# A change to a kernel

A Trainium2 kernel in raw Bass. Each change is traced through the code before it is run; then its result is given, and at the end why.

## The inputs

From the reference program:

~~~python
D_MODEL = 2048
BATCH = 1
SEQ = 256
DEPTH = 2
N_MIXERS = 2
N_RET_LAYERS = (DEPTH + 1) // 2
N_MLA_LAYERS = DEPTH // 2
EPS = 1e-6
ROPE_BASE = 10000.0
BLOCK = 128
RET_HEADS = 8
RET_DK = D_MODEL // RET_HEADS
RET_DV = 2 * RET_DK
RET_WIDTH = RET_HEADS * RET_DV
RET_QK = RET_HEADS * RET_DK
RET_IN = 2 * RET_QK + 2 * RET_WIDTH
MLA_HEADS = 16
MLA_NOPE = 128
MLA_ROPE = 64
MLA_V = 128
MLA_Q_RANK = 512
MLA_KV_RANK = 512
MLA_WIDTH = MLA_HEADS * MLA_V
MLA_IN = MLA_Q_RANK + MLA_KV_RANK + MLA_ROPE + MLA_WIDTH
DEPTH_2 = 1
HEAD_DIM = 64
N_FOX_HEADS = 16
N_DIL_HEADS = 16
FOX_WIDTH = N_FOX_HEADS * HEAD_DIM
DIL_WIDTH = N_DIL_HEADS * HEAD_DIM
MIX_WIDTH = FOX_WIDTH + DIL_WIDTH
ROPE_THETA = 500000.0
ROPE_DIM = HEAD_DIM // 4
DILATED_PAIRS = ((128, 1), (512, 4), (2048, 16))
Q_BLOCK = 128
PEER_HEADS = 8
PEER_N_KEYS = 128
PEER_N_EXPERTS = PEER_N_KEYS * PEER_N_KEYS
PEER_KEY_DIM = 256
PEER_HALF = PEER_KEY_DIM // 2
PEER_TOPK = 16
PEER_TOKEN_BLOCK = 128
def setup_inputs(seed=0):
    out = dict(first_inputs(seed))
    for name, value in second_inputs(seed + 1).items():
        if name != "x":
            out[name + "_2"] = value
    return out
def setup_inputs(seed=0):
    import zlib
    import numpy as np
    out = dict(_drawn_inputs(seed))
    spreads = {}
    factors = {'ada_b': 3.973,
     'ret_gn_g': 4.089,
     'mla_q_norm_g': 8.0,
     'mla_kv_norm_g': 7.938,
     'fox_out_gain_2': 19.013,
     'dil_out_gain_2': 18.431,
     'ffn_norm_gain_2': 34.31,
     'final_norm_gain_2': 7.443}
    for name, (base, spread) in spreads.items():
        noise = np.random.default_rng([zlib.crc32(name.encode()), seed]).standard_normal(out[name].shape)
        drawn = base * np.exp(spread * noise) if base else spread * noise
        out[name] = jnp.asarray(drawn.astype(out[name].dtype))
    for name, factor in factors.items():
        out[name] = (out[name] * factor).astype(out[name].dtype)
    return out
~~~

## The kernel

This version passes the check below. Parts that the changes do not touch are left out, as marked.

~~~python
from contextlib import ExitStack
import numpy as np
import concourse.bass as bass
from concourse import mybir
from concourse.alu_op_type import AluOpType as ALU
F = mybir.dt.float32
FR = mybir.dt.float32r
I32 = mybir.dt.int32
U32 = mybir.dt.uint32
ACT = mybir.ActivationFunctionType
# ... lines 11 to 16 stand in the diff
C2 = 0.0019350051879882812
C3 = 3.0199157663e-07
MAGIC = 12582912.0
PI_IN = 3.1415925
K_ID, K_ONE, K_PM, K_PD, K_TRI = 0, 128, 256, 384, 512
# ... lines 22 to 29 stand in the diff
    pm = np.zeros((128, 128), np.float32)
    pd = np.zeros((128, 128), np.float32)
    for b in (0, 64):
# ... lines 33 to 46 left out
    t[:, K_CM:K_CM + 384] = both(k <= q, np.zeros((256, 256), np.float32))
    count = ((q - k <= 128) & (k <= q)).astype(int) + ((k <= q) & ((q - k) % 4 == 0)) + ((k <= q) & ((q - k) % 16 == 0))
    t[:, K_DM:K_DM + 384] = both(count > 0, np.log(np.maximum(count, 1)).astype(np.float32))
    inv = (500000.0 ** (-np.arange(0, 16, 2) / 16)).astype(np.float32)
    ang = np.arange(256, dtype=np.float32)[None, :] * inv[:, None]
    for b in (0, 8, 64, 72):
        t[b:b + 8, K_DC:K_DC + 256] = np.cos(ang.astype(np.float64))
        t[b:b + 8, K_DS:K_DS + 256] = np.sin(ang.astype(np.float64))
    for b in (16, 80):
        t[b:b + 48, K_DC:K_DC + 256] = 1.0
# ... lines 57 to 62 stand in the diff
    return t, dec.astype(np.float32).reshape(128, 2048)
class Sig:
    def __init__(self, sem, keys, step=1):
        self.sem, self.step, self.made = sem, step, 0
        self.place = {k: i + 1 for i, k in enumerate(keys)}
    def at(self, key):
        return self.sem, self.step * self.place[key]
    def to(self, key):
        self.made += 1
        assert self.place[key] == self.made, (key, self.made)
        return self.sem, self.step
# ... lines 74 to 76 left out
    def to(self):
        self.n += 1
        return self.sem, 1
    def at(self):
        return self.sem, self.n
def flat(x):
    return x.rearrange("p a b -> p (a b)")
def build(nc, A, out):
    ctx = ExitStack()
    with ctx:
        def sem(name):
            return ctx.enter_context(nc.semaphore(name))
        def sig(name, keys, step=1):
            return Sig(sem(name), keys, step)
        def dma_sig(name, keys=("all",)):
            return Sig(sem(name), keys, 16)
# ... lines 93 to 101 left out
        bank = [ps[:, i, :] for i in range(8)]
        def at(off, *shape, of=arena):
            n = int(np.prod(shape))
            (lo_, _), seg = next((k, v) for k, v in of.items() if k[0] <= off and off + n <= k[1])
            a = seg[:, off - lo_:off - lo_ + n]
            if len(shape) == 2:
                a = a.rearrange("p (a b) -> p a b", a=shape[0])
            if len(shape) == 3:
                a = a.rearrange("p (a b c) -> p a b c", a=shape[0], b=shape[1])
            return a
        KB = 256
        X = at(0, 2, D)
        HT = (at(16 * KB, 16, 256, of=arena_r), at(32 * KB, 16, 256, of=arena_r))
        RAWS = 48 * KB
        HLS = 80 * KB
        YG = 112 * KB
        GBA = at(144 * KB, D)
        GBB = at(152 * KB, D)
        W = 160 * KB
# ... lines 121 to 126 left out
        IDN = cst[:, K_ID:K_ID + 128]
# ... lines 128 to 135 left out
        LBO = small[0]
# ... lines 137 to 140 left out
        st = sm(64)
# ... lines 142 to 145 left out
        epsc = sm(1)
        SQ = sm(2, 4)
# ... lines 148 to 174 left out
        RT = [at(144 * KB + 512 + 512 * i, 512) for i in range(2)]
        OS = (at(16 * KB, 16, 256, of=arena_r), at(32 * KB, 16, 256, of=arena_r))
        DM, DC, DS = GBA[:, 0:384], GBA[:, 384:640], GBA[:, 640:896]
        O = at(YG, 2, D)
        FV, DV = at(YG + 4096, 2, 1024), at(YG + 6144, 2, 1024)
        FQ, FK, DQ, DK = (at(W + i * 2048, 8, 256) for i in range(4))
        RAW2 = [at(152 * KB, 512), at(144 * KB + 1408, 512)]
        RT2 = [at(152 * KB + 512 + 512 * i, 512) for i in range(2)]
        LF, LA, LM = (at(152 * KB + 1536 + 32 * i, 2, 16) for i in range(3))
        CTT, NCT = at(144 * KB + 896, 256), at(144 * KB + 1152, 256)
# ... lines 185 to 209 stand in the diff
        def rows(src, k0, nk, c, n):
            return src[k0:k0 + nk * 128, c:c + n].rearrange("(k p) n -> p k n", p=128)
        def unit(src, k0, c, n=512, nk=2):
            return lambda ap: [(ap[:, 0:nk * n].rearrange("p (k n) -> p k n", k=nk), rows(src, k0, nk, c, n))]
        ticks = []
        def addw(fns, n=1024):
            for fn in fns:
                plan.append(("w", n, fn, None))
                if ticks and sum(p[0] == "w" for p in plan) % 9 in (1, 3, 5, 7, 8):
                    plan.append(ticks.pop(0))
        def ada_entry(layer, g, u):
            return ("ada", 1024, unit(A["ada_w"][layer], u * 256, g * 512), (layer, g, u))
        def cols512(src, c, nu=8):
# ... lines 223 to 313 left out
        def acc_of(layer, g):
            j = turn_of(layer, g)
            return [GBB[:, j * 512 + h * 1024:(j + 1) * 512 + h * 1024] for h in range(2)] + [GBA[:, j * 512:(j + 1) * 512]]
        before = {}
# ... lines 318 to 321 left out
        for i, p in enumerate(plan):
            if p[0] == "ada" and p[3][0:2] not in first and p[3][2] == 7:
                nxt = next((w for w, e in enumerate(entry_of) if e > i), NW)
# ... lines 325 to 333 stand in the diff
        ada_v = sig("ada_v", ada_entries)
        ada_g = sig("ada_g", [i for i in ada_entries if plan[i][3][0:2] in first and plan[i][3][2] % 2])
        summed = sig("summed", groups)
# ... lines 337 to 398 left out
        hn_made = sig("hn_made", range(2))
        key_turned, key_copied = sig("key_turned", range(4)), sig("key_copied", range(4))
        query_copied = sig("query_copied", [(g, p) for g in range(4) for p in range(2)])
        quads = [(t, g) for t in range(2) for g in range(4)]
        sel_scored, sel_copied = sig("sel_scored", quads), sig("sel_copied", quads)
        sel_ranked = sig("sel_ranked", [(t, f) for t in range(2) for f in range(2)])
# ... lines 405 to 411 stand in the diff
        def bank_of_pair(x, p):
            return bank[BANK_OF[x, p]]
        def raw_of(w):
# ... lines 415 to 417 left out
            return parts[w % 4][0][:, 0:plan[entry_of[w]][1]]
        def lo_of(w):
            return parts[w % 4][1][:, 0:plan[entry_of[w]][1]]
# ... lines 421 to 428 stand in the diff
            for x, (name, n) in enumerate((("c", 16), ("norm_g", 32), ("attn_norm_gain_2", 16), ("ffn_norm_gain_2", 16),
                                           ("mla_q_norm_g", 4), ("mla_kv_norm_g", 4), ("fox_out_gain_2", 8),
                                           ("dil_out_gain_2", 8))):
                sp.dma_start(ROWA[r0:r0 + n, :], A[name].rearrange("a (n p) -> (a n) p", p=128)).then_inc(*d_rows.to(x))
                r0 += n
            sp.dma_start(ROWB[0:96, :], A["ada_b"].rearrange("a (n p) -> (a n) p", p=128)).then_inc(*d_rows.to(8))
            sp.dma_start(ROWB[96:128, :], A["ret_gn_g"].rearrange("a (n p) -> (a n) p", p=128)).then_inc(*d_rows.to(9))
            for i, (kind, n, fn, info) in enumerate(plan):
                if i >= 8:
                    o = i - 8
                    if plan[o][0] == "w":
                        sp.wait_ge(*lo_made.at(w_of[o]))
                    elif plan[o][0] == "ada":
                        sp.wait_ge(*ada_v.at(o))
                        if o in ada_g.place:
                            sp.wait_ge(*ada_g.at(o))
                    else:
# ... lines 446 to 451 stand in the diff
            sp.wait_ge(*d_out.at(1))
        def gpsimd(g):
            g.dma_start(X, A["x"][0].rearrange("(t p) d -> p t d", p=128)).then_inc(*d_x.to("all"))
            g.dma_start(PI.bitcast(I32), A["positions"][0].partition_broadcast(128)).then_inc(*d_pos.to("all"))
            g.dma_start(flat(DTAB), A["decay"]).then_inc(*d_dec.to("all"))
            g.dma_start(fb, A["forget_bias_2"][0].partition_broadcast(128)).then_inc(*d_fb.to("all"))
            steps = Chain(sem("pool_steps"))
            spare = GBA[:, 1024:1536]
            g.wait_ge(*cact_made.at(0))
            for i in ada_entries:
# ... lines 462 to 467 left out
                if u == 1:
# ... lines 469 to 471 left out
                    g.tensor_scalar(acc, w, cact[:, k:k + 1], None, ALU.mult).then_inc(*ada_g.to(i))
                else:
                    g.wait_ge(*ada_g.at(entry_of_ada[layer, gr, u - 2]))
                    g.wait_ge(*landed[i])
                    g.tensor_scalar(spare, w, cact[:, k:k + 1], None, ALU.mult).then_inc(*steps.to())
                    g.wait_ge(*steps.at())
                    g.tensor_tensor(acc, acc, spare, ALU.add).then_inc(*ada_g.to(i))
            g.wait_ge(*att_out.at(("M", 15)))
            g.wait_ge(*rotated.at(("M", 3)))
            g.dma_start(GBA, A["final_norm_g"].partition_broadcast(128)).then_inc(*d_fg.to("all"))
            g.wait_ge(*fin_scaled.at((3, 1)))
# ... lines 483 to 501 stand in the diff
                if w >= NW:
                    return
# ... lines 504 to 506 left out
                s.copy(hi_of(w), raw_of(w)).then_inc(*hi_made.to(w))
            def turn(x, p, scale, bias, dst):
# ... lines 509 to 524 left out
                s.copy(flat(dst[0][:, 2 * p:2 * p + 2, :]), T).then_inc(*turn_hi.to((x, p)))
            def norm(x, col):
                s.activation(st[:, col:col + 2], st[:, col:col + 2], ACT.Sqrt, bias=epsc).then_inc(*root.to(x))
                s.wait_ge(*rstd.at(x))
                for n in range(4):
                    sl = slice(n * 512, (n + 1) * 512)
                    s.activation(XN[:, 1, sl], X[:, 1, sl], ACT.Copy, scale=st[:, col + 1:col + 2]).then_inc(*scaled_a.to((x, n)))
            def project_out(x, w0, units):
                for n in range(4):
                    for u in range(units):
                        cast(w0 + n * units + u + 4)
                    for t in range(2):
# ... lines 537 to 539 left out
                        s.activation(SQJ[t], X[:, t, n * 512:(n + 1) * 512], ACT.Square, scale=float(D) ** -0.5,
                                     accum_out=SQ[:, t, n:n + 1]).then_inc(*out_sq.to((x, n, t)))
            def gate_copy(y, g):
                s.wait_ge(*gate_sum.at((y, g)))
                s.copy((GBA, GBB)[y][:, g * 512:(g + 1) * 512], bank[7]).then_inc(*gate_row.to((y, g)))
            def exps(x, i):
                L, j = LB[i % 2], i % 2
                for t, (c0, c1) in enumerate(halves2):
                    s.wait_ge(*maxed.at((x, i, t)))
                    s.activation(L[:, c0:c1], L[:, c0:c1], ACT.Exp, bias=mn[:, j, t:t + 1], scale=-1.0,
                                 accum_out=sums[:, j, t:t + 1]).then_inc(*expd.to((x, i, t)))
            def flip_copy(x, i):
# ... lines 552 to 554 left out
                s.copy(PTB[i % 2], bank[6][:, 0:384]).then_inc(*flip_copied.to((x, i)))
            s.wait_ge(*col_a.at(0))
            s.activation(cact, colA[:, 0:16], ACT.Silu).then_inc(*cact_made.to(0))
            s.wait_ge(*d_x.at("all"))
            s.wait_ge(*eps_set.at(0))
            s.wait_ge(*col_b.at(0))
            s.activation(XN[:, 0, :], X[:, 0, :], ACT.Square, scale=float(D) ** -0.5, accum_out=st[:, 0:1]).then_inc(*sq_a.to("N0"))
# ... lines 562 to 579 left out
            def v_copy(h):
                w = 21 if h == 0 else 24 * h + 15
                for t in range(2):
                    s.wait_ge(*(used_up if t else first_bank).at(w))
                    s.copy(VV[:, t, :], bank[2 + t]).then_inc(*v_copied.to((h, t)))
            def g_act(h):
# ... lines 586 to 588 left out
                for p in range(2):
                    s.wait_ge(*(used_up if p else first_bank).at(w))
                    s.activation(flat(SG[:, 2 * p:2 * p + 2, :]), bank[4 + p], ACT.Silu).then_inc(*g_silu.to((h, p)))
            def ret_roots(h):
                for t in range(2):
                    s.wait_ge(*ret_var.at((h, t)))
                    s.activation(st[:, 8 + t:9 + t], mv[:, t, 1:2], ACT.Sqrt, bias=epsc).then_inc(*ret_root.to((h, t)))
# ... lines 596 to 624 left out
            for part in range(2):
# ... lines 626 to 630 left out
                for t in range(2):
                    c = 4 + 2 * part + t
                    s.wait_ge(*(used_up if t else first_bank).at(w0 + 7))
                    s.activation(CTOK[:, t, part * 512:(part + 1) * 512], bank[2 * part + t], ACT.Square,
                                 scale=float(512) ** -0.5, accum_out=st[:, c:c + 1]).then_inc(*steps.to())
# ... lines 636 to 700 left out
            s.activation(st[:, 10:12], st[:, 10:12], ACT.Sqrt, bias=epsc).then_inc(*root.to("X"))
            for n in range(4):
                for t in range(2):
# ... lines 704 to 706 left out
                    s.activation(SQJ[t], X[:, t, n * 512:(n + 1) * 512], ACT.Square, scale=float(D) ** -0.5,
                                 accum_out=SQ[:, t, n:n + 1]).then_inc(*fin_sq.to((n, t)))
# ... lines 709 to 717 left out
            s.activation(LA, LA, ACT.Ln, bias=1.0).then_inc(*forget_ln.to(0))
            for g in range(6):
# ... lines 720 to 722 left out
                for p in range(2):
                    s.wait_ge(*(used_up if p else first_bank).at(w0 + 7))
                    src = bank[FOX_BANK[g] + p]
# ... lines 726 to 732 left out
            def dil_groups():
                for g in range(6):
# ... lines 735 to 740 left out
                    for p in range(2):
                        s.wait_ge(*(used_up if p else first_bank).at(w0 + 7))
                        if g < 4:
                            k = 2 * g + p
                            if k >= 2:
                                s.wait_ge(*rotated.at(("D", k - 2)))
                            s.copy(RAW2[k % 2], bank[b0 + p]).then_inc(*rot_copied.to(("D", k)))
                        else:
                            s.copy(DV[:, p, (g - 4) * 512:(g - 3) * 512], bank[b0 + p]).then_inc(*dv_copied.to((g - 4, p)))
# ... lines 750 to 764 left out
            for t, part in mixes:
                c = 16 + 2 * t + part
                s.wait_ge(*att_out.at(("L", 15)))
                s.activation(at(W + (2 * t + part) * 1024, 1024), O[:, t, part * 1024:(part + 1) * 1024], ACT.Square,
                             scale=float(1024) ** -0.5, accum_out=st[:, c:c + 1]).then_inc(*steps.to())
                s.wait_ge(*steps.at())
                s.activation(st[:, c:c + 1], st[:, c:c + 1], ACT.Sqrt, bias=epsc).then_inc(*mix_root.to((t, part)))
# ... lines 772 to 779 left out
            def sel_copy(t, g):
# ... lines 781 to 783 left out
                s.copy(SC[:, g * 512:(g + 1) * 512], bank[g]).then_inc(*sel_copied.to((t, g)))
            s.wait_ge(*turn_lo.at(("E", 7)))
            for g in range(4):
# ... lines 787 to 791 left out
                for p in range(2):
                    s.wait_ge(*(used_up if p else first_bank).at(PQW + 8 * g + 7))
                    c = 4 * g + 2 * p
                    s.copy(flat(QT[:, c:c + 2, :]), bank[4 + 2 * (g % 2) + p]).then_inc(*query_copied.to((g, p)))
            for t in range(2):
                for g in range(4):
                    if (t, g) not in ((0, 0), (0, 1)):
                        sel_copy(t, g)
# ... lines 800 to 812 stand in the diff
            def entries(end):
                while cursor[0] < end:
                    i = cursor[0]
# ... lines 816 to 818 left out
                    elif plan[i][0] == "w":
                        w = w_of[i]
                        v.wait_ge(*hi_made.at(w))
                        v.tensor_tensor(lo_of(w), raw_of(w), hi_of(w).bitcast(F), ALU.subtract).then_inc(*lo_made.to(w))
# ... lines 823 to 841 left out
            def modulation(layer, g):
# ... lines 843 to 845 left out
                v.tensor_tensor(mod[:, c:c + 4], bank[7][:, o:o + 4], colB[:, c:c + 4], ALU.add).then_inc(*modded.to((layer, g)))
# ... lines 847 to 851 left out
            def turn(x, p, scale, bias, dst):
# ... lines 853 to 867 left out
                v.tensor_tensor(l, T, h.bitcast(F), ALU.subtract).then_inc(*turn_lo.to((x, p)))
            def norm(x, col):
                v.wait_ge(*root.at(x))
                v.reciprocal(st[:, col:col + 2], st[:, col:col + 2]).then_inc(*rstd.to(x))
# ... lines 872 to 874 left out
                for n in range(4):
                    sl = slice(n * 512, (n + 1) * 512)
                    v.tensor_scalar(XN[:, 0, sl], X[:, 0, sl], st[:, col:col + 1], None, ALU.mult).then_inc(*scaled_v.to((x, n)))
            def mean_square(x, col, last):
                v.wait_ge(*last)
                v.tensor_reduce(st[:, col:col + 2], SQ, AX.X, ALU.add).then_inc(*mean_sq.to(x))
# ... lines 881 to 889 left out
            def project_out(x, w0, units, gate):
                for n in range(4):
# ... lines 892 to 894 left out
                    for t in range(2):
                        xs = X[:, t, n * 512:(n + 1) * 512]
                        v.wait_ge(*(used_up if t else first_bank).at(w0 + n * units + units - 1))
                        if gate is None:
                            v.tensor_tensor(xs, bank[b0 + t], xs, ALU.add).then_inc(*out_added.to((x, n, t)))
                        else:
                            if n:
                                v.wait_ge(*out_added.at((x, n - 1, t)))
                            v.tensor_tensor(OT[:, t, :], bank[b0 + t], gate[:, n * 512:(n + 1) * 512],
                                            ALU.mult).then_inc(*out_read.to((x, n, t)))
                            v.wait_ge(*out_read.at((x, n, t)))
                            v.tensor_tensor(xs, OT[:, t, :], xs, ALU.add).then_inc(*out_added.to((x, n, t)))
# ... lines 907 to 1160 left out
            for n in range(4):
                for t in range(2):
                    xs = X[:, t, n * 512:(n + 1) * 512]
# ... lines 1164 to 1227 left out
            for t, part in mixes:
# ... lines 1229 to 1231 left out
                v.reciprocal(st[:, c:c + 1], st[:, c:c + 1]).then_inc(*steps.to())
                v.wait_ge(*steps.at())
                v.tensor_scalar(ap, ap, st[:, c:c + 1], None, ALU.mult).then_inc(*mix_normed.to((t, part)))
# ... lines 1235 to 1242 left out
            v.wait_ge(*d_ff.at("all"))
            v.wait_ge(*turn_lo.at(("E", 7)))
            for t in range(2):
                if t:
                    v.wait_ge(*scaled_a.at(("E", 3)))
                v.tensor_tensor(HN[:, t, :], HN[:, t, :], GBB, ALU.mult).then_inc(*hn_made.to(t))
            for g in range(4):
                v.wait_ge(*key_turned.at(g))
                v.tensor_copy(flat(KT[:, 4 * g:4 * g + 4, :]), bank[g]).then_inc(*key_copied.to(g))
            def top16(src, val, idx, wk, done):
                v.max(val[:, 0:8], src).then_inc(*steps.to())
                yield
                v.wait_ge(*steps.at())
                v.max_index(idx[:, 0:8], val[:, 0:8], src).then_inc(*steps.to())
                yield
                v.wait_ge(*steps.at())
                v.match_replace(wk, val[:, 0:8], src, -3.0e38).then_inc(*steps.to())
# ... lines 1260 to 1266 left out
            def select(t):
                for f in range(2):
# ... lines 1269 to 1278 left out
                    v.tensor_copy(IDF[:, a, :], IDX[:, a, :].bitcast(U32)).then_inc(*steps.to())
                    yield
                    v.wait_ge(*steps.at())
                    v.tensor_tensor(CA.rearrange("p h (i j) -> p h i j", i=16),
                                    V2[:, :, 0, :].unsqueeze(3).broadcast_to([128, 4, 16, 16]),
                                    V2[:, :, 1, :].unsqueeze(2).broadcast_to([128, 4, 16, 16]), ALU.add).then_inc(*steps.to())
# ... lines 1285 to 1288 left out
                    s6 = slice(64 * f, 64 * f + 64)
# ... lines 1290 to 1292 left out
                    v.tensor_scalar(II[1][:, s6].bitcast(U32), TC[:, s6].bitcast(U32), 15, None, ALU.bitwise_and).then_inc(*steps.to())
                    yield
                    E4 = EQ.rearrange("p (h k) i -> p h k i", h=4)
                    for p in range(2):
                        v.wait_ge(*steps.at())
                        v.tensor_copy(IF[p][:, s6], II[p][:, s6].bitcast(U32)).then_inc(*steps.to())
                        yield
                        v.wait_ge(*steps.at())
                        v.tensor_tensor(EQ, IF[p][:, s6].unsqueeze(2).broadcast_to([128, 64, 16]),
                                        IOTA.unsqueeze(1).broadcast_to([128, 64, 16]), ALU.is_equal).then_inc(*steps.to())
                        yield
                        v.wait_ge(*steps.at())
                        v.tensor_tensor(E4, E4, I2[:, :, p, :].unsqueeze(2).broadcast_to([128, 4, 16, 16]),
# ... lines 1306 to 1315 stand in the diff
                v.tensor_tensor(GT[t], TV, TV[:, :, 0:1].broadcast_to([128, 8, 16]), ALU.subtract).then_inc(*gate_in.to(t))
                yield
                v.wait_ge(*gate_exp.at(t))
                v.tensor_reduce(GS, GT[t], AX.X, ALU.add).then_inc(*steps.to())
                yield
                v.wait_ge(*steps.at())
                v.reciprocal(GS, GS).then_inc(*steps.to())
                yield
                v.wait_ge(*steps.at())
                v.tensor_tensor(GT[t], GT[t], GS.unsqueeze(2).broadcast_to([128, 8, 16]), ALU.mult).then_inc(*gate_made.to(t))
                v.wait_ge(*gate_made.at(t))
# ... lines 1327 to 1332 left out
            for g in range(4):
                for u in range(8):
                    step(PQW + 8 * g + u)
                    if g >= 2 and u % 2:
                        for _ in range(8):
                            if left:
                                next(choice)
                                left -= 1
# ... lines 1341 to 1372 stand in the diff
                if free[b]:
                    pe.wait_ge(*free[b])
            def three(o, l, r, start, stop):
# ... lines 1376 to 1452 left out
            def gate_rows(y, g):
# ... lines 1454 to 1456 left out
                pe.matmul(bank[7], ONES, flat(DG), start=True, stop=True).then_inc(*gate_sum.to((y, g)))
                free[7] = gate_row.at((y, g))
            pe.wait_ge(*d_cst.at("all"))
            pe.wait_ge(*d_rows.at(9))
            pe.transpose(bank[0][:, 0:104], ROWA[0:104, :], IDN[0:104, 0:104])
            pe.transpose(bank[0][:, 128:256], ROWB, IDN).then_inc(*cols.to(0))
# ... lines 1463 to 1715 left out
            for x, qT, kT, vt in (("X", FQ, FK, FV), ("L", DQ, DK, DV)):
# ... lines 1717 to 1747 left out
                if x == "X":
                    for _ in work:
                        pass
                    pe.wait_ge(*rotated.at(("D", 7)))
# ... lines 1752 to 1776 left out
            for g in range(4):
# ... lines 1778 to 1785 left out
                for p in range(2):
                    free[b0 + p] = query_copied.at((g, p))
            for t in range(2):
# ... lines 1789 to 1794 stand in the diff
        block.scalar(scalar)
        block.vector(vector)
        block.tensor(tensor)
_INS = ["x", "c", "positions", "ada_w", "ada_b", "norm_g", "ret_w_in", "ret_gn_g", "ret_w_out", "mla_w_in",
        "mla_q_norm_g", "mla_w_uq", "mla_kv_norm_g", "mla_w_ukv", "mla_w_out", "final_norm_g", "attn_norm_gain_2",
        "w_in_2", "forget_bias_2", "fox_out_gain_2", "dil_out_gain_2", "w_out_2", "ffn_norm_gain_2",
        "peer_query_2", "peer_sub_keys_2", "peer_down_2", "peer_up_2", "final_norm_gain_2"]
def kernel(**inputs):
    import concourse.bacc as _bacc
    from concourse.bass_utils import run_bass_kernel_spmd as _run
    nc = _bacc.Bacc("TRN2", target_bir_lowering=False, num_devices=1)
    arrays, A = {}, {}
# ... lines 1807 to 1812 stand in the diff
    out = nc.dram_tensor("out_0", (1, 256, D), F, kind="ExternalOutput").ap()
    build(nc, A, out)
    r = _run(nc, [arrays], core_ids=[0])
    return r.results[0]["out_0"]
~~~

## The check

Each version is built for the chip and then run in the instruction-level simulator with its race detector on. The run must end, and the outputs must be finite and agree with the reference within bounds. A version can fail by a data race, a semaphore race, a deadlock, NaN or inf, wrong values, a read of memory that it has not written, or a refusal by the build. The simulator fills memory that was never written with NaN and refuses most reads of bytes that still belong to an earlier tile. The race detector takes semaphore waits and drains, with what follows from them, as order. Queue order serves between TensorE's matmuls and transposes, except in the row-tile case below; on another engine it does not order a compute instruction's write after an earlier compute instruction's read, whatever the distance. It also counts as data races, when nothing orders them, two engines on one PSUM bank and 32-partition quadrant, reads included; two matmuls from different row tiles of one tiling mode into one bank and quadrant; and two Pool instructions in which different Q7 cores both read or both write the same 16 partitions, the cores being counted from each operand's start partition. A wait on an engine's compute instruction covers its earlier compute instructions. Most reads of SBUF or PSUM bytes last written under another tensor's name are refused, padding included.

## Change 1, to the kernel above

~~~diff
--- before.py
+++ after.py
@@ -11,6 +11,9 @@
 AX = mybir.AxisListType
 D = 2048
 NG = 8
+DCOL = 1024
+NU = 6
+NS = 4
 EPS = 1e-6
 TWO_PI_INV = 0.15915494309189535
 C1 = 6.28125
@@ -22,8 +25,10 @@
 K_CM, K_INV, K_IOTA = 640, 1024, 1026
 K_DM, K_DC, K_DS = 1042, 1426, 1682
 K_END = 1938
+K_STEP = 1938
+K_ALL = 2066
 def tables():
-    t = np.zeros((128, K_END), np.float32)
+    t = np.zeros((128, K_ALL), np.float32)
     p = np.arange(128)
     t[:, K_ID:K_ID + 128] = np.eye(128)
     t[:, K_ONE:K_ONE + 128] = 1.0
@@ -57,6 +62,7 @@
     t[:, K_INV] = (10000.0 ** (-np.arange(0, 256, 2) / 256)).astype(np.float32)
     t[:, K_INV + 1] = (10000.0 ** (-np.arange(0, 64, 2) / 64)).astype(np.float32)[p % 32]
     t[:, K_IOTA:K_IOTA + 16] = np.arange(16)
+    t[:, K_STEP:K_ALL] = np.arange(128)
     g = np.log1p(-np.exp2(-5.0 - np.arange(8)))
     n = np.arange(256)[None, :] - p[:, None]
     dec = np.stack([np.where(n >= 0, np.exp(a * np.maximum(n, 0)), 0.0) for a in g], axis=1) / 16.0
@@ -185,25 +191,36 @@
         HN = XN
         QT = at(YG + 4096, 16, 256)
         KT = at(W, 16, 128)
-        JUNK = at(16 * KB, D)
-        pz = [W + 2048]
-        def pt_(*shape):
-            o = pz[0]
-            pz[0] += int(np.prod(shape))
-            return at(o, *shape)
-        SC, CA, EQ = pt_(D), pt_(4, 256), pt_(64, 16)
-        VAL, IDX, IDF = pt_(16, 16), pt_(16, 16), pt_(16, 16)
-        WK = GBA[:, 768:1024]
-        TV, TC = pt_(8, 16), pt_(128)
+        SC = at(W + 2048, D)
+        def column(o):
+            cell = [o]
+            def take_(*shape):
+                a = at(cell[0], *shape)
+                cell[0] += int(np.prod(shape))
+                return a, cell[0]
+            return take_
+        scratch, kept = column(W + 4096), column(192 * KB + K_DM)
+        CA, EQ = scratch(4, 256)[0], scratch(64, 16)[0]
+        VAL, IDX, IDF = scratch(16, 16)[0], scratch(16, 16)[0], scratch(16, 16)[0]
+        TV, TC = scratch(8, 16)[0], scratch(128)[0]
+        WK, scratch_end = scratch(256)
+        assert scratch_end <= 192 * KB, scratch_end
         II = [GBA[:, 128 * i:128 + 128 * i] for i in range(2)]
         IF = [GBA[:, 256 + 128 * i:384 + 128 * i] for i in range(2)]
-        EF = [GBA[:, 512 + 128 * i:640 + 128 * i] for i in range(2)]
-        EI = [pt_(128) for _ in range(2)]
-        GT = [pt_(8, 16) for _ in range(2)]
-        HD = [pt_(128) for _ in range(2)]
-        GS = pt_(8)
-        assert pz[0] <= 192 * KB, pz[0]
+        EF = [[GBA[:, 512 + 256 * t + 128 * i:640 + 256 * t + 128 * i] for i in range(2)] for t in range(2)]
+        EI, GT, HD, CFT, IXT = ([kept(*n)[0] for _ in range(2)] for n in ((128,), (8, 16), (128,), (128,), (2, 128)))
+        GS, STEP = kept(8)[0], kept(128)[0]
+        G16, kept_end = kept(128)
+        assert kept_end <= LBO + 4 * 384, kept_end
         gbuf = [at(RAWS + i * 2048, D) for i in range(NG)]
+        ubuf = [at(144 * KB + 1024 * i, D - DCOL) for i in range(2)] + [at(YG + 1024 * i, D - DCOL) for i in range(4)]
+        sbuf = [at(W + 4096 + DCOL * i, DCOL) for i in range(NS)]
+        OH1 = [at(152 * KB + 512 * i, 4, 128) for i in range(2)]
+        OH2 = [at(152 * KB + 1024 + 512 * i, 4, 128) for i in range(2)]
+        CO = [[(0, 64, at(16 * KB, 64, 128)), (64, 32, at(YG + 4096, 32, 128)), (96, 32, at(W, 32, 128))],
+              [(0, 64, at(RAWS, 64, 128)), (64, 64, at(HLS, 64, 128))]]
+        def coef_of(t, i2):
+            return next(ap[:, i2 - a, :] for a, n, ap in CO[t] if a <= i2 < a + n)
         plan = []
         raws = [at(RAWS + i * 1024, 1024) for i in range(8)]
         parts = [(at(HLS + i * 2048, 1024, of=arena_r), at(HLS + i * 2048 + 1024, 1024, of=arena_r)) for i in range(4)]
@@ -325,9 +342,11 @@
                 sum_after[nxt - 4 + 2] = p[3][0:2]
         d_cst, d_rows = dma_sig("d_cst"), dma_sig("d_rows", range(10))
         d_x, d_pos, d_dec, d_fb = (dma_sig(n) for n in ("d_x", "d_pos", "d_dec", "d_fb"))
-        d_fg, d_tab, d_ff, d_f2 = (dma_sig(n) for n in ("d_fg", "d_tab", "d_ff", "d_f2"))
+        d_fg, d_tab, d_ff, d_f2, d_step = (dma_sig(n) for n in ("d_fg", "d_tab", "d_ff", "d_f2", "d_step"))
         d_out = dma_sig("d_out", range(2))
-        d_g = [dma_sig(f"d_g{i}", range(64)) for i in range(NG)]
+        d_g = [dma_sig(f"d_g{i}", range(32)) for i in range(NG)]
+        d_u = [dma_sig(f"d_u{i}", range(43)) for i in range(NU)]
+        d_s = [dma_sig(f"d_s{i}", range(32)) for i in range(NS)]
         hi_made = sig("hi_made", range(NW))
         lo_made = sig("lo_made", range(NW))
         used_up = sig("used_up", range(NW))
@@ -405,7 +424,18 @@
         chosen = sig("chosen", [(t, f) for t in range(2) for f in range(2)])
         gate_in, gate_exp, gate_made = sig("gate_in", range(2)), sig("gate_exp", range(2)), sig("gate_made", range(2))
         rows_used = sig("rows_used", range(512))
-        gelud = sig("gelud", range(2))
+        gelud, coef_made = sig("gelud", range(2)), sig("coef_made", range(2))
+        index_turned, index_copied = sig("index_turned", range(2)), sig("index_copied", range(2))
+        coef_turned, coef_copied = sig("coef_turned", range(2)), sig("coef_copied", range(2))
+        fours = [(t, q) for t in range(2) for q in range(32)]
+        first_hot_a, first_hot_v = sig("first_hot_a", fours[0:32]), sig("first_hot_v", fours[32:])
+        second_less, second_hot = sig("second_less", fours), sig("second_hot", fours)
+        built, stored = sig("built", fours), sig("stored", fours)
+        block_used = sig("block_used", range(127))
+        dense_made = sig("dense_made", range(4))
+        gain_made = sig("gain_made", [0])
+        dense_added = sig("dense_added", range(4))
+        last_sq, last_sum = sig("last_sq", range(2)), sig("last_sum", range(2))
         last_root, last_made = sig("last_root", range(2)), sig("last_made", range(2))
         BANK_OF = {(x, p): 6 + p % 2 if x == "N0" else (6, 7, 0, 1)[p] if x == "C" else (4 + p) % 8 for x, p in pairs}
         GATE_BANK, FOX_BANK = (4, 6, 4, 6), (2, 4, 6, 0, 2, 4)
@@ -421,8 +451,7 @@
         def bc2(a):
             return a.unsqueeze(1).broadcast_to([128, 2, 256])
         halves2 = ((0, 128), (128, 384))
-        down, up = A["peer_down_2"][0], A["peer_up_2"][0]
-        picks = [(tab, t, j) for tab in range(2) for t in range(2) for j in range(128)]
+        down, up_rows, up_blocks = A["peer_down_2"][0], A["up_rows"], A["up_blocks"]
         def sync(sp):
             sp.dma_start(cst, A["table"][:, 0:K_DM]).then_inc(*d_cst.to("all"))
             r0 = 0
@@ -446,6 +475,11 @@
                         sp.wait_ge(*key_turned.at(2 * (o - key_entry) + 1))
                 for dst, src in fn(raws[i % 8]):
                     sp.dma_start(dst, src).then_inc(wsem[i % 8], 16)
+            sp.wait_ge(*gate_made.at(1))
+            for b in range(128):
+                if b >= NS:
+                    sp.wait_ge(*block_used.at(b - NS))
+                sp.dma_start(sbuf[b % NS], up_blocks[b]).then_inc(*d_s[b % NS].to(b // NS))
             for t in range(2):
                 sp.wait_ge(*last_made.at(t))
                 sp.dma_start(out[0][t * 128:(t + 1) * 128, :], X[:, t, :]).then_inc(*d_out.to(t))
@@ -483,19 +517,46 @@
             g.dma_start(GBA[:, 0:896], A["table"][:, K_DM:K_END]).then_inc(*d_tab.to("all"))
             g.wait_ge(*att_out.at(("L", 15)))
             g.dma_start(GBB, A["ffn_norm_gain_2"][0].partition_broadcast(128)).then_inc(*d_ff.to("all"))
-            g.wait_ge(*hn_made.at(1))
-            g.dma_start(GBB, A["final_norm_gain_2"].partition_broadcast(128)).then_inc(*d_f2.to("all"))
+            g.dma_start(STEP, A["table"][:, K_STEP:K_ALL]).then_inc(*d_step.to("all"))
+            g.dma_start(G16[0:16, :], A["final_norm_gain_2"].rearrange("(n p) -> n p", p=128)).then_inc(*d_f2.to("all"))
+            def second_half(t, q):
+                if (t, q) == (0, 0):
+                    g.wait_ge(*d_step.at("all"))
+                    g.wait_ge(*hn_made.at(1))
+                if q == 0:
+                    g.wait_ge(*index_copied.at(t))
+                if 32 * t + q >= 2:
+                    g.wait_ge(*built.at(fours[32 * t + q - 2]))
+                g.tensor_tensor(OH2[q % 2], STEP.unsqueeze(1).broadcast_to([128, 4, 128]),
+                                IXT[t][:, 1, 4 * q:4 * q + 4].unsqueeze(2).broadcast_to([128, 4, 128]),
+                                ALU.subtract).then_inc(*second_less.to((t, q)))
             g.wait_ge(*query_copied.at((3, 1)))
-            for n, (tab, t, j) in enumerate(picks):
-                i = n % NG
+            for n in range(256):
+                i, t, j = n % NG, n // 128, n % 128
                 if j % 64 == 0:
                     g.wait_ge(*chosen.at((t, j // 64)))
                 if n >= NG:
                     g.wait_ge(*rows_used.at(n - NG))
                 g.indirect_dma_start(
-                    out=gbuf[i], out_offset=None, in_=up if tab else down,
+                    out=gbuf[i], out_offset=None, in_=down,
                     in_offset=bass.IndirectOffsetOnAxis(ap=EI[t][:, j:j + 1].bitcast(U32), axis=0)
                 ).then_inc(*d_g[i].to(n // NG))
+                if t and j >= 16 and j % 3 == 1 and j // 3 - 5 < 32:
+                    second_half(0, j // 3 - 5)
+            for n in range(256):
+                i, t, j = n % NU, n // 128, n % 128
+                if n == 0:
+                    g.wait_ge(*index_copied.at(1))
+                elif n == 2:
+                    g.wait_ge(*rows_used.at(255))
+                if n >= NU:
+                    g.wait_ge(*rows_used.at(256 + n - NU))
+                g.indirect_dma_start(
+                    out=ubuf[i], out_offset=None, in_=up_rows,
+                    in_offset=bass.IndirectOffsetOnAxis(ap=EI[t][:, j:j + 1].bitcast(U32), axis=0)
+                ).then_inc(*d_u[i].to(n // NU))
+                if 2 <= n < 34:
+                    second_half(1, n - 2)
         def scalar(s):
             steps = Chain(sem("act_steps"))
             def cast(w):
@@ -800,13 +861,62 @@
                 s.wait_ge(*gate_in.at(t))
                 s.activation(GT[t], GT[t], ACT.Exp).then_inc(*gate_exp.to(t))
             for t in range(2):
+                s.wait_ge(*index_turned.at(t))
+                s.mul(IXT[t][:, 0, :], bank[4 + t][:, 0:128], 1.0 if t else -1.0)
+                s.copy(IXT[t][:, 1, :], bank[4 + t][:, 128:256]).then_inc(*index_copied.to(t))
+            def store(t, q):
+                s.wait_ge(*built.at((t, q)))
+                src = bank[6 + q % 2].rearrange("p (t i) -> p i t", t=4)
+                for a, n, ap in CO[t]:
+                    r = s.copy(ap[:, :, 4 * q:4 * q + 4], src[:, a:a + n, :])
+                r.then_inc(*stored.to((t, q)))
+            for t in range(2):
                 s.wait_ge(*rows_used.at(128 * t + 127))
                 s.activation(HD[t], HD[t], ACT.Gelu_apprx_tanh).then_inc(*gelud.to(t))
+                s.wait_ge(*coef_turned.at(t))
+                s.copy(CFT[t], bank[4 + t][:, 256:384]).then_inc(*coef_copied.to(t))
+                if t == 0:
+                    s.wait_ge(*d_step.at("all"))
+                    s.wait_ge(*coef_copied.at(0))
+                for q in range(33):
+                    o1, o2 = OH1[q % 2], flat(OH2[q % 2])
+                    if q < 32:
+                        s.wait_ge(*second_less.at((t, q)))
+                        if t == 0:
+                            if q >= 2:
+                                s.wait_ge(*built.at((0, q - 2)))
+                            for k in range(4):
+                                c = 4 * q + k
+                                s.activation(o1[:, k, :], STEP, ACT.Abs, bias=IXT[0][:, 0, c:c + 1])
+                        s.activation(o2, o2, ACT.Abs).then_inc(*steps.to())
+                        s.wait_ge(*steps.at())
+                        if t == 0:
+                            s.activation(flat(o1), flat(o1), ACT.Relu, scale=-1.0, bias=1.0)
+                        s.activation(o2, o2, ACT.Relu, scale=-1.0, bias=1.0).then_inc(*second_hot.to((t, q)))
+                        if t == 0:
+                            s.wait_ge(*second_hot.at((t, q)))
+                            for k in range(4):
+                                c = 4 * q + k
+                                r = s.activation(o1[:, k, :], o1[:, k, :], ACT.Copy, scale=CFT[0][:, c:c + 1])
+                            r.then_inc(*first_hot_a.to((0, q)))
+                    if q:
+                        store(t, q - 1)
             for t in range(2):
                 s.wait_ge(*rows_used.at(256 + 128 * t + 127))
-                s.activation(SC, X[:, t, :], ACT.Square, scale=float(D) ** -0.5, accum_out=st[:, 24 + t:25 + t]).then_inc(*steps.to())
+                s.activation(GBB[:, 0:D - DCOL], X[:, t, DCOL:], ACT.Square, scale=float(D) ** -0.5,
+                             accum_out=st[:, 24 + 3 * t:25 + 3 * t]).then_inc(*steps.to())
                 s.wait_ge(*steps.at())
-                s.activation(st[:, 24 + t:25 + t], st[:, 24 + t:25 + t], ACT.Sqrt, bias=epsc).then_inc(*last_root.to(t))
+            for t in range(2):
+                for b in range(2):
+                    c = 24 + 3 * t + 1 + b
+                    s.wait_ge(*dense_added.at(2 * t + b))
+                    r = s.activation(GBB[:, 0:512], X[:, t, b * 512:(b + 1) * 512], ACT.Square, scale=float(D) ** -0.5,
+                                     accum_out=st[:, c:c + 1])
+                    r.then_inc(*(last_sq.to(t) if b else steps.to()))
+                    s.wait_ge(*(last_sq.at(t) if b else steps.at()))
+            for t in range(2):
+                s.wait_ge(*last_sum.at(t))
+                s.activation(st[:, 30 + t:31 + t], st[:, 30 + t:31 + t], ACT.Sqrt, bias=epsc).then_inc(*last_root.to(t))
         def vector(v):
             steps = Chain(sem("dve_steps"))
             cursor = [0]
@@ -1306,10 +1416,10 @@
                                         ALU.mult).then_inc(*steps.to())
                         yield
                         v.wait_ge(*steps.at())
-                        v.tensor_reduce(EF[p][:, s6], EQ, AX.X, ALU.add).then_inc(*steps.to())
+                        v.tensor_reduce(EF[t][p][:, s6], EQ, AX.X, ALU.add).then_inc(*steps.to())
                         yield
                     v.wait_ge(*steps.at())
-                    v.scalar_tensor_tensor(out=EI[t][:, s6].bitcast(U32), in0=EF[0][:, s6], scalar=128.0, in1=EF[1][:, s6],
+                    v.scalar_tensor_tensor(out=EI[t][:, s6].bitcast(U32), in0=EF[t][0][:, s6], scalar=128.0, in1=EF[t][1][:, s6],
                                            op0=ALU.mult, op1=ALU.add).then_inc(*chosen.to((t, f)))
                     v.wait_ge(*chosen.at((t, f)))
                     yield
@@ -1341,32 +1451,55 @@
             while left:
                 next(choice)
                 left -= 1
-            for n, (tab, t, j) in enumerate(picks):
+            for n in range(256):
+                t, j = n // 128, n % 128
                 if n:
                     next(choice, None)
                     next(choice, None)
                 v.wait_ge(*d_g[n % NG].at(n // NG))
-                if tab == 0:
-                    if n:
-                        v.wait_ge(*rows_used.at(n - 1))
-                    v.tensor_tensor_reduce(JUNK, gbuf[n % NG], HN[:, t, :], 1.0, 0.0, ALU.mult, ALU.add,
-                                           HD[t][:, j:j + 1]).then_inc(*rows_used.to(n))
-                else:
-                    if j == 0:
-                        v.wait_ge(*gelud.at(t))
-                        v.wait_ge(*gate_made.at(t))
-                        v.tensor_tensor(HD[t], HD[t], flat(GT[t]), ALU.mult).then_inc(*steps.to())
-                        v.wait_ge(*steps.at())
-                    v.wait_ge(*rows_used.at(n - 1))
-                    v.scalar_tensor_tensor(out=X[:, t, :], in0=gbuf[n % NG], scalar=HD[t][:, j:j + 1], in1=X[:, t, :],
-                                           op0=ALU.mult, op1=ALU.add).then_inc(*rows_used.to(n))
-                    if j == 127:
-                        v.wait_ge(*last_root.at(t))
-                        v.reciprocal(st[:, 24 + t:25 + t], st[:, 24 + t:25 + t]).then_inc(*steps.to())
-                        v.wait_ge(*steps.at())
-                        v.wait_ge(*d_f2.at("all"))
-                        v.scalar_tensor_tensor(out=X[:, t, :], in0=X[:, t, :], scalar=st[:, 24 + t:25 + t], in1=GBB,
-                                               op0=ALU.mult, op1=ALU.mult).then_inc(*last_made.to(t))
+                v.tensor_tensor_reduce(gbuf[n % NG], gbuf[n % NG], HN[:, t, :], 1.0, 0.0, ALU.mult, ALU.add,
+                                       HD[t][:, j:j + 1]).then_inc(*rows_used.to(n))
+                if j == 127:
+                    v.wait_ge(*gelud.at(t))
+                    v.wait_ge(*gate_made.at(t))
+                    v.tensor_tensor(HD[t], HD[t], flat(GT[t]), ALU.mult).then_inc(*coef_made.to(t))
+                    v.wait_ge(*coef_made.at(t))
+            for n in range(256):
+                t, j = n // 128, n % 128
+                v.wait_ge(*d_u[n % NU].at(n // NU))
+                if n:
+                    v.wait_ge(*rows_used.at(256 + n - 1))
+                v.scalar_tensor_tensor(out=X[:, t, DCOL:], in0=ubuf[n % NU], scalar=HD[t][:, j:j + 1], in1=X[:, t, DCOL:],
+                                       op0=ALU.mult, op1=ALU.add).then_inc(*rows_used.to(256 + n))
+                if 2 <= n < 34:
+                    q = n - 2
+                    if q == 0:
+                        v.wait_ge(*coef_copied.at(1))
+                    v.wait_ge(*built.at(fours[30 + q]))
+                    for k in range(4):
+                        c = 4 * q + k
+                        r = v.tensor_scalar(OH1[q % 2][:, k, :], STEP, IXT[1][:, 0, c:c + 1], CFT[1][:, c:c + 1],
+                                            ALU.is_equal, ALU.mult)
+                    r.then_inc(*first_hot_v.to((1, q)))
+            for t in range(2):
+                for b in range(2):
+                    xs = X[:, t, b * 512:(b + 1) * 512]
+                    v.wait_ge(*dense_made.at(2 * t + b))
+                    v.tensor_tensor(xs, bank[2 * t + b], xs, ALU.add).then_inc(*dense_added.to(2 * t + b))
+            v.wait_ge(*gain_made.at(0))
+            for t in range(2):
+                v.wait_ge(*last_sq.at(t))
+                v.tensor_reduce(st[:, 30 + t:31 + t], st[:, 24 + 3 * t:27 + 3 * t], AX.X, ALU.add).then_inc(*last_sum.to(t))
+            for t in range(2):
+                v.wait_ge(*last_root.at(t))
+                v.reciprocal(st[:, 30 + t:31 + t], st[:, 30 + t:31 + t]).then_inc(*steps.to())
+                v.wait_ge(*steps.at())
+                v.wait_ge(*dense_added.at(2 * t + 1))
+                for b in range(4):
+                    xs = X[:, t, b * 512:(b + 1) * 512]
+                    r = v.scalar_tensor_tensor(out=xs, in0=xs, scalar=st[:, 30 + t:31 + t], in1=bank[4 + b],
+                                               op0=ALU.mult, op1=ALU.mult)
+                r.then_inc(*last_made.to(t))
         def tensor(pe):
             free = [None] * 8
             def take(b):
@@ -1789,6 +1922,49 @@
                 for g in range(4):
                     if (t, g) not in ((0, 0), (0, 1)):
                         sel_scores(t, g)
+            for t in range(2):
+                take(4 + t)
+                pe.wait_ge(*chosen.at((t, 1)))
+                for p in range(2):
+                    r = pe.transpose(bank[4 + t][:, p * 128:(p + 1) * 128], EF[t][p], IDN)
+                r.then_inc(*index_turned.to(t))
+                free[4 + t] = index_copied.at(t)
+            take(6)
+            take(7)
+            for t in range(2):
+                take(4 + t)
+                pe.wait_ge(*coef_made.at(t))
+                pe.transpose(bank[4 + t][:, 256:384], HD[t], IDN).then_inc(*coef_turned.to(t))
+                free[4 + t] = coef_copied.at(t)
+                for q in range(32):
+                    b = 6 + q % 2
+                    take(b)
+                    pe.wait_ge(*(first_hot_v if t else first_hot_a).at((t, q)))
+                    pe.wait_ge(*second_hot.at((t, q)))
+                    for k in range(4):
+                        r = pe.matmul(bank[b][:, k * 128:(k + 1) * 128], OH1[q % 2][:, k, :], OH2[q % 2][:, k, :],
+                                      start=True, stop=True)
+                    r.then_inc(*built.to((t, q)))
+                    free[b] = stored.at((t, q))
+            for b in range(4, 8):
+                take(b)
+            pe.wait_ge(*d_f2.at("all"))
+            for n in range(16):
+                r = pe.matmul(bank[4 + n // 4][:, (n % 4) * 128:(n % 4 + 1) * 128], IDN[0:16, n:n + 1].broadcast_to([16, 128]),
+                              G16[0:16, :], start=True, stop=True)
+            r.then_inc(*gain_made.to(0))
+            for b in range(4):
+                take(b)
+            for i2 in range(128):
+                pe.wait_ge(*d_s[i2 % NS].at(i2 // NS))
+                for t in range(2):
+                    for b in range(2):
+                        r = pe.matmul(bank[2 * t + b], coef_of(t, i2), sbuf[i2 % NS][:, b * 512:(b + 1) * 512],
+                                      start=i2 == 0, stop=i2 == 127)
+                        if i2 == 127:
+                            r.then_inc(*dense_made.to(2 * t + b))
+                if i2 < 127:
+                    r.then_inc(*block_used.to(i2))
         block = ctx.enter_context(nc.Block())
         block.sync(sync)
         block.gpsimd(gpsimd)
@@ -1807,6 +1983,9 @@
     table, decay = tables()
     every = {n: np.ascontiguousarray(inputs[n]) for n in _INS}
     every["table"], every["decay"] = table, decay
+    rows = every.pop("peer_up_2")[0]
+    every["up_rows"] = np.ascontiguousarray(rows[:, DCOL:])
+    every["up_blocks"] = np.ascontiguousarray(rows[:, 0:DCOL].reshape(128, 128, DCOL).transpose(1, 0, 2))
     for name, a in every.items():
         arrays[f"in_{name}"] = a
         A[name] = nc.dram_tensor(f"in_{name}", a.shape, mybir.dt.from_np(a.dtype), kind="ExternalInput").ap()
~~~

### Trace

1. The diff in order.
- Constants: `DCOL`, `NU`, `NS`. The table widens to `K_ALL` = 2066 with a 0..127 ramp.
- Buffers: `JUNK` goes. `scratch` starts at `W + 4096` and `kept` at `192 * KB + K_DM`. New are `ubuf`, `sbuf`, `OH1`, `OH2`, `CO`, `CFT`, `IXT`, `STEP`, `G16`; `EF` is per `t`.
- Semaphores: `d_step`, `d_u`, `d_s` and some twenty compute signals.
- Sync streams 128 blocks.
- Pool gathers 256 down rows and 256 half-width up rows, and makes `OH2` differences.
- ScalarE copies indices, makes one-hots, stores coefficients and squares the result.
- VectorE accumulates half the columns and finishes.
- TensorE adds transposes, 256 one-hot products, gain rows and a 128-step dense accumulation.
- Host: `up_rows`, `up_blocks`.

2. Space. Scratch is 1024+1024+3·256+128+128+256 = 3328 words, ending at W+7424, under W+8192 = `192 * KB`. Kept is 4·256+512+8+128+128 = 1800 words from 50194, ending at 51994. The assert needs `LBO` ≥ 50458. The lines that set `small` are left out, so this cannot be totalled and no fault can rest on it. The same holds for the segment bounds inside `at`. The total semaphore count cannot be formed either.

3. Overlays. `OH1`+`OH2` fill exactly `GBB` (2048 words). Its last earlier reader is the `HN` multiply; Pool waits `hn_made.at(1)` before `OH2`, and ScalarE waits `second_less.at((0, 0))` before `OH1`. `ubuf[0..1]` is `GBA`, which holds `II`, `IF`, `EF`. Gather n=0 waits `index_copied.at(1)`, which follows `index_turned(1)` and `chosen.at((1, 1))`, so every `EF` reader is finished. For `ubuf[2..5]` at `YG`, n=2 waits `rows_used.at(255)`, the last `HN` read.

4. `CO[0]` takes 16..48 KB, `QT`'s bytes, and W..W+4096 (`KT` and `SC`). Is `SC` still being ranked for t=1? `store(0, 0)` waits `built`, and TensorE passes `chosen.at((1, 1))` before any `built`; `SC` is dead by then. `QT` and `KT` are read by TensorE itself before. `CO[1]` covers all `gbuf` bytes. Its first store follows `coef_made(1)`, after n=255. `sbuf` sits on scratch, and `sp.wait_ge(*gate_made.at(1))` comes after the last `TV` read.

5. `STEP` and `G16` are loaded at kept offsets 1544 and 1672, after `att_out.at(("L", 15))`. That follows the last use of the attention buffers. ScalarE and Pool wait `d_step`. VectorE reads `STEP` only after `built(0,30)`, which carries that wait. TensorE waits `d_f2`.

6. Can ordering stall at n=127? VectorE waits `gelud.at(0)`. ScalarE reaches it only after `gate_in.at(1)` and both `index_turned`, so `choice` must have passed t=1's `gate_in` within 2·127 = 254 advances. The printed yields suggest five per `top16`: 8·5 + 2 + 4·5 + 2 + 8 + 1 = 73 per half. That makes about 150 for t=0 and 147 up to `gate_in(1)`, or 297. Some were consumed by `left` before the loop, at least through `chosen(0,0)`, since nothing in the loop can start without it. That leaves about 224, so the wait is reachable by n≈112. The count uses unprinted lines and has a margin near 30. Pool's later block at n=144 (`second_half(0, 0)`) has more slack.

7. The t=0 pipeline. q=0..1 need no `built`. At q=2 Pool and ScalarE wait `built(0,0)`; TensorE needs `first_hot_a`, `second_hot`. `built(0,2)` waits `stored(0,0)`, issued in ScalarE's q=1 trip. At q=31, j=109 and `built(0,29)` is available. The q=32 trip stores 31. No cycle.

8. The t=1 pipeline. Pool n=2 gathers and then makes (1,0) after `built(0,30)`. VectorE n=2 needs `d_u[2]`, already issued, and makes `first_hot_v(1,0)`. Pool n=4 waits `built(1,0)`, reachable. VectorE n=33 makes q=31. Gather n=6 waits `rows_used(256)`. Nothing circular. The `d_u` count reaches 255//6 = 42, inside range(43). `d_s` reuse is gated by `block_used(b-4)`, maximum key 123.

9. Same-engine hazards. Does `tensor_tensor_reduce` without a wait on n-1 race? It writes `gbuf[n % 8]` in place and a separate `HD` column, and the next gather into that slot waits `rows_used(n)`. In ScalarE the `Abs` results are waited through `steps`, and `Relu` through `second_hot`, before the scaled Copy. `IXT` is read as bias after `coef_copied.at(0)`, which covers the index copies. At t=1, `o2` alone is touched, again behind `steps`. The final `GBB` scratch overlays `OH1`; ScalarE had waited `built(1,31)`.

10. PSUM. Index turns use banks 4 and 5, products 6 and 7, all through `take`. `first_mm` on four column slices of one bank is harmless: the Trainium skill's PSUM page says it clears bits, not data, and each slice is finished in one matmul. Gain rows likewise. Dense groups own banks 0..3 separately. `take(6)`/`take(7)` wait the last stores, so all of `CO` is complete before `coef_of`. VectorE reads bank 0 while TensorE writes bank 1, which are different banks.

11. Values. ScalarE's t=0 forms |step − i1| with the index negated by `-1.0`, then relu(1−|·|); t=1 uses `is_equal` on +i1. The product over choices gives coef[i1, i2] per token. The store puts (i2, token) in `CO`. `up_blocks[i2][i1]` is row i1·128+i2, matching `scalar=128.0` on `EF[t][0]`. Both column halves are covered: 0..1023 dense, 1024..2047 gathered. The gain selector column n with `G16` gives gain[n·128+j] on all partitions.

12. Finish. Three partial squares, 24+3t..26+3t, each carry 1/D; their sum goes to 30+t, then root and reciprocal. `last_sq.at(t)` covers the earlier squares. The last multiply waits `dense_added(2t+1)`, which follows all `rows_used` in VectorE order, and has one PSUM tensor input, which is legal. `broadcast_to([16, 128])` on fp32 weights is a step-0 free read with partitions from dim 0.

13. Weighing. No printed line yields a fault. The riskiest access is `CO[0]` over `SC`, closed by `pe.wait_ge(*chosen.at((t, 1)))`. The residual risks are the unprinted `LBO` for the assert and the yield count at n=127. The forecast is a pass.

Verdict before the run: it passes the check (chance of passing: 77 in 100).

### Result

The version passed the check. It also gave the right result on a Trainium2 chip.

## Why change 1 passed

A near version failed with a data race:

~~~text
RaceCondition: Single-core race (core 0)
WRITE(s48_52) without proper synchronization with prior op READ(s48_52) which is PE instruction #11100, but this WRITE is only synchronized with PE instructions through #11080.
Prior Instruction I-25751 :  PE Matmult out=[dt.float32@ps_set+1536:[[4096, 128], [1, 512]]] in=[dt.float32@s160_58_set+4608:[[8192, 128], [1, 512]], dt.float32@s48_52_set:[[8192, 128], [1, 128]]] start_tensor_calc=True stop_tensor_calc=False tile_size=(128, 128) tile_position=(0, 0)  update:S[block_used]++1
[cut]
~~~

From that version to this one:

~~~diff
--- before.py
+++ after.py
@@ -904,5 +904,5 @@
             for t in range(2):
                 s.wait_ge(*rows_used.at(256 + 128 * t + 127))
-                s.activation(at(RAWS, D - DCOL), X[:, t, DCOL:], ACT.Square, scale=float(D) ** -0.5,
+                s.activation(GBB[:, 0:D - DCOL], X[:, t, DCOL:], ACT.Square, scale=float(D) ** -0.5,
                              accum_out=st[:, 24 + 3 * t:25 + 3 * t]).then_inc(*steps.to())
                 s.wait_ge(*steps.at())
@@ -911,5 +911,5 @@
                     c = 24 + 3 * t + 1 + b
                     s.wait_ge(*dense_added.at(2 * t + b))
-                    r = s.activation(at(RAWS, 512), X[:, t, b * 512:(b + 1) * 512], ACT.Square, scale=float(D) ** -0.5,
+                    r = s.activation(GBB[:, 0:512], X[:, t, b * 512:(b + 1) * 512], ACT.Square, scale=float(D) ** -0.5,
                                      accum_out=st[:, c:c + 1])
                     r.then_inc(*(last_sq.to(t) if b else steps.to()))
~~~

The change makes RAWS a live TensorE operand: `CO[1]` starts with `at(RAWS, 64, 128)`, and `coef_of` reads that part in the dense loop for `i2` 0 to 63. The most fragile spot is the throwaway output of ScalarE's final squares of `X[:, t, DCOL:]`, which starts after `rows_used.at(256 + 128 * t + 127)`, with no wait on any dense matmul.

The near version put that output at `at(RAWS, D - DCOL)`. Its message names a write to `s48_52` against PE #11100: `start_tensor_calc=True`, output at +1536 (bank 3), `block_used` incremented. That is the t=1, b=1 matmul of `i2` = 0. The write was synchronized only through #11080. The 16 gain matmuls and 4 dense ones make up the 20 between, so #11080 is likely the last one-hot product, known to ScalarE through `s.wait_ge(*built.at((t, q)))` in `store(1, 31)`.

This version writes `GBB[:, 0:D - DCOL]`, exactly the 1024 words of `OH1`. Their last readers are those one-hot products, which the same `built` wait covers; gain and dense matmuls read `IDN`, `G16`, `CO` and `sbuf`. Successive squares are separated by the `steps` and `last_sq` waits. The deciding rule is the check's: a write must be ordered after another engine's earlier read by a semaphore.

The trace in hindsight. Step 9 decided it: "The final `GBB` scratch overlays `OH1`; ScalarE had waited `built(1,31)`" is exactly what separates this version from the near one, though step 13 ranked `CO[0]` over `SC` as riskiest. The recounts hold: 3328 and 1800 words, `LBO` at least 50458, key 42 of `d_u`, key 123 of `block_used`. Step 2's `LBO` and segment bounds and step 6's yields (five per `top16`, 297 in all) rested on left-out lines. The pass settles that the assert, the bounds and the semaphore total are accepted and that the n=127 wait is met; it does not confirm the margin near 30.

To carry over. When a change turns an old staging region into a matmul operand, check every throwaway output placed there, including an activation kept only for its `accum_out`, against the last TensorE read its engine has waited for.
